# A change to a kernel

A Trainium2 kernel in raw Bass. Each change is traced through the code before it is run; then its result is given, and at the end why.

## The inputs

From the reference program:

~~~python
D_MODEL = 2048
BATCH = 1
SEQ = 256
DEPTH = 2
MEM_LEN = 256
HEAD_DIM = 128
RET_HEADS = 4
RET_WIDTH = RET_HEADS * HEAD_DIM
RET_CHUNK = 128
MLA_HEADS = 4
MLA_NOPE = 128
MLA_ROPE = 64
MLA_V = 128
MLA_Q_RANK = 384
MLA_KV_RANK = 128
MLA_WIDTH = MLA_HEADS * MLA_V
ATTN_BLOCK = 128
MLSTM_HEADS = 4
MLSTM_WIDTH = MLSTM_HEADS * HEAD_DIM
MLSTM_CHUNK = 128
CONV_WIDTH = 4
MEM_HEADS = 4
MEM_WIDTH = MEM_HEADS * HEAD_DIM
MIX_WIDTH = RET_WIDTH + MLA_WIDTH + MLSTM_WIDTH + MEM_WIDTH
ROPE_THETA = 10000.0
LN_EPS = 1e-5
RMS_EPS = 1e-6
DEEPNORM_ALPHA = (2 * DEPTH) ** 0.25
DEEPNORM_BETA = (8 * DEPTH) ** -0.25
IN_SPLITS = (RET_WIDTH, RET_WIDTH, RET_WIDTH,
             MLA_Q_RANK, MLA_KV_RANK, MLA_ROPE,
             MLSTM_WIDTH, MLSTM_WIDTH, MLSTM_WIDTH,
             MLSTM_HEADS, MLSTM_HEADS,
             MEM_WIDTH,
             MIX_WIDTH)
IN_WIDTH = sum(IN_SPLITS)
kernel_name = "hymba_ret_mla_mlstm_deepnorm"
_drawn_inputs = setup_inputs
def setup_inputs(seed: int = 0) -> dict:
    key = jax.random.key(seed)
    ks = jax.random.split(key, 24)
    f32 = jnp.float32
    def nrm(k, shape, std):
        return jax.random.normal(k, shape, f32) * std
    def gain(k, shape):
        return 1.0 + 0.02 * jax.random.normal(k, shape, f32)
    L = DEPTH
    return {
        "x": nrm(ks[0], (BATCH, SEQ, D_MODEL), 1.0),
        "mem": nrm(ks[1], (BATCH, MEM_LEN, D_MODEL), 1.0),
        "positions": jnp.tile(jnp.arange(SEQ, dtype=jnp.int32)[None, :], (BATCH, 1)),
        "w_in": nrm(ks[2], (L, D_MODEL, IN_WIDTH), D_MODEL ** -0.5),
        "ret_norm_g": gain(ks[3], (L, RET_WIDTH)),
        "mla_q_norm_g": gain(ks[4], (L, MLA_Q_RANK)),
        "mla_w_uq": nrm(ks[5], (L, MLA_Q_RANK, MLA_HEADS * (MLA_NOPE + MLA_ROPE)), MLA_Q_RANK ** -0.5),
        "mla_kv_norm_g": gain(ks[6], (L, MLA_KV_RANK)),
        "mla_w_ukv": nrm(ks[7], (L, MLA_KV_RANK, MLA_HEADS * (MLA_NOPE + MLA_V)), MLA_KV_RANK ** -0.5),
        "ml_conv_w": nrm(ks[8], (L, CONV_WIDTH, MLSTM_WIDTH), CONV_WIDTH ** -0.5),
        "ml_conv_b": nrm(ks[9], (L, MLSTM_WIDTH), 0.02),
        "ml_w_q": nrm(ks[10], (L, MLSTM_HEADS, HEAD_DIM, HEAD_DIM), HEAD_DIM ** -0.5),
        "ml_w_k": nrm(ks[11], (L, MLSTM_HEADS, HEAD_DIM, HEAD_DIM), HEAD_DIM ** -0.5),
        "ml_i_bias": nrm(ks[12], (L, MLSTM_HEADS), 0.1),
        "ml_f_bias": jnp.linspace(3.0, 6.0, MLSTM_HEADS, dtype=f32)[None, :] + nrm(ks[13], (L, MLSTM_HEADS), 0.1),
        "ml_skip": gain(ks[14], (L, MLSTM_WIDTH)),
        "ml_norm_g": gain(ks[15], (L, MLSTM_WIDTH)),
        "w_mem_kv": nrm(ks[16], (L, D_MODEL, 2 * MEM_WIDTH), D_MODEL ** -0.5),
        "w_out": nrm(ks[17], (L, MIX_WIDTH, D_MODEL), DEEPNORM_BETA * MIX_WIDTH ** -0.5),
        "ln_g": gain(ks[18], (L, D_MODEL)),
        "ln_b": nrm(ks[19], (L, D_MODEL), 0.02),
    }
def setup_inputs(seed=0):
    import zlib
    import numpy as np
    out = dict(_drawn_inputs(seed))
    spreads = {}
    factors = {'mem': 3.695,
     'ret_norm_g': 8.0,
     'mla_q_norm_g': 8.0,
     'mla_kv_norm_g': 8.0,
     'ml_conv_b': 8.0,
     'ml_i_bias': 64.0,
     'ml_skip': 23.343,
     'ml_norm_g': 8.0,
     'w_mem_kv': 3.553}
    for name, (base, spread) in spreads.items():
        noise = np.random.default_rng([zlib.crc32(name.encode()), seed]).standard_normal(out[name].shape)
        drawn = base * np.exp(spread * noise) if base else spread * noise
        out[name] = __import__('jax').numpy.asarray(drawn.astype(out[name].dtype))
    for name, factor in factors.items():
        out[name] = (out[name] * factor).astype(out[name].dtype)
    return out
~~~

## The kernel

This version passes the check below. Parts that the changes do not touch are left out, as marked.

~~~python
from contextlib import ExitStack
import numpy as np
import concourse.bass as bass
from concourse import mybir
F32 = mybir.dt.float32
F32R = mybir.dt.float32r
I32 = mybir.dt.int32
ALU = mybir.AluOpType
ACT = mybir.ActivationFunctionType
AX = mybir.AxisListType
P = 128
DEPTH = 2
D_MODEL = 2048
SEQ = 256
MEM_LEN = 256
HEADS = 4
HD = 128
NOPE, ROT = 128, 64
QRANK, KVRANK = 384, 128
TAPS = 4
NT = SEQ // P
KT = D_MODEL // P
GROUPS = 4
W = HEADS * HD
# ... lines 25 to 33 left out
_names = ("rq", "rk", "rv", "aq", "akv", "ape", "lx", "lv", "lo", "li", "lf", "cq", "z")
COL = dict(zip(_names, np.concatenate([[0], np.cumsum(_sizes)[:-1]]).tolist()))
AKV_W = 256
SMALL = AKV_W - KVRANK
C_GATE, C_CQ = ROT, ROT + 2 * HEADS
QHEAD = SMALL - C_CQ
# ... lines 40 to 48 stand in the diff
CI = {c[0]: i for i, c in enumerate(CHUNKS)}
OUT0 = CI["out0"]
# ... lines 51 to 53 left out
SPAN = [KT // 2 if layout == "feat" else KT for _, _, layout in CHUNKS]
# ... lines 55 to 64 left out
RING = 5
# ... lines 66 to 74 left out
FR, FM = HD // 2, ROT // 2
# ... lines 76 to 78 left out
def _put(table, slot, *step):
    table.setdefault(slot, []).append(step)
for _j in range(8):
# ... lines 82 to 100 left out
for _j in range(8):
# ... lines 102 to 104 left out
    if _j:
        _put(FIRST_ACT, 2 * _j - 1, "m_hi", _j + 1)
_put(FIRST_ACT, 0, "m_hi", 1)
_put(FIRST_ACT, 44, "rotary", 0)
for _h in range(HEADS):
    _put(ACT_AT, (76, 80, 86, 92)[_h], "mem_exp", _h)
# ... lines 111 to 133 stand in the diff
    _put(LATER_DVE, 21 + 2 * _j, "x_lo", _j)
    _put(FIRST_DVE, 16 + 2 * _j, "x_lo", _j)
# ... lines 136 to 142 stand in the diff
    _put(DVE_AT, (76, 80, 86, 92)[_h], "mem_max", _h)
    _put(DVE_AT, (78, 82, 88, 94)[_h], "mem_norm", _h)
    _put(DVE_AT, 85 + 6 * _h + _h // 2, "lo", "mem_pT", _h)
    _put(DVE_AT, 158 + 6 * _h, "mla_max", _h)
    _put(DVE_AT, 162 + 6 * _h, "mla_norm", _h)
# ... lines 148 to 160 stand in the diff
        (111, "ml_gap", 0), (112, "ml_gap", 1), (119, "ml_gap", 2), (120, "ml_gap", 3),
        (115, "ml_weigh", 0), (117, "ml_weigh", 1), (124, "ml_weigh", 2), (126, "ml_weigh", 3), (126, "skip", 0),
        (127, "ml_out", 0), (128, "ml_out", 1), (132, "ml_out", 2), (134, "ml_out", 3),
        (136, "cell_gate", 0), (137, "cell_gate", 1), (139, "cell_stats", 0), (140, "cell_stats", 1),
        (142, "cell_norm", 0), (144, "cell_norm", 1), (145, "turn", "cell"),
        (137, "q_rope", 0), (138, "q_rope", 1), (139, "turn_rotary", 0),
        (162, "cellT", 0), (168, "cellT", 1),
        (148, "rope_rq", 0), (150, "rope_rq", 1), (152, "turn", "rq"),
# ... lines 169 to 184 stand in the diff
    _put(LATER_ACT, _t, "kept_hi", _n)
    _put(LATER_DVE, _t + 1, "kept_lo", _n)
for _k in range(3):
    _put(ACT_AT, 48 + _k, "wuq", _k)
    _put(DVE_AT, 49 + _k, "lo", "wuq", _k)
_put(ACT_AT, 121, "cqT", 0)
# ... lines 191 to 220 left out
    def __init__(self, sem, per_layer, before=0, step=1):
        self.sem, self.per_layer, self.before, self.step = sem, per_layer, before, step
    def at(self, layer, i):
        return layer * (self.per_layer * self.step) + (self.before + i + 1) * self.step
def build_trunk(nc, a, out):
    ctx = ExitStack()
    with ctx:
        def sb(name, shape, dt=F32):
            return ctx.enter_context(nc.sbuf_tensor(name, shape, dt))
        def signal(name, per_layer, before=0, step=1):
            return Signal(ctx.enter_context(nc.semaphore(name)), per_layer, before, step)
# ... lines 232 to 244 left out
        Y = sb("Y", [P, KT * SEQ])
        raw = sb("raw", [P, RAW, 2 * 512])
        hi, lo = sb("hi", [P, RING, 512], F32R), sb("lo", [P, RING, 512], F32R)
# ... lines 248 to 258 left out
        B, Br = zip(*(row_of[i] for i in range(10)))
# ... lines 260 to 285 left out
        heads = lambda buf: buf[:, 0:1024].rearrange("p (h t) -> p h t", h=HEADS)
# ... lines 287 to 295 left out
        cell = B[5][:, 0:1024].rearrange("p (i w) -> p i w", i=NT)
# ... lines 297 to 313 left out
        yT = Y[:, :].rearrange("p (k t) -> p k t", k=KT)
        junk = tmp
        turn_from = {"c": B[7][:, 0:1024], "cell": B[5][:, 0:1024], "rq": Y[:, 1024:2048], "rk": Y[:, 2048:3072],
                     "ret": Y[:, 0:1024]}
        squares = {"c": B[8][:, 0:1024], "cell": B[6][:, 0:1024], "rq": Y[:, 0:1024], "rk": Y[:, 3072:4096],
                   "ret": B[7][:, 0:1024]}
        turn_to = {"c": B[7][:, 0:1024], "cell": B[5][:, 0:1024], "rq": B[0][:, 0:1024], "rk": B[8][:, 0:1024],
                   "ret": B[8][:, 0:1024]}
        squares["rot"], turn_to["rot"] = B[3][:, 0:6 * P], B[8][:, 0:6 * P]
# ... lines 323 to 328 stand in the diff
            return turn_to[name].rearrange("p (a i j r) -> p j i a r", a=4, i=NT, j=4)[:, j]
        early = [Br[i][:, :].rearrange("p (a k t) -> p a k t", a=2, k=2) for i in (1, 2, 3, 0)]
        def y_part(part, j):
            if j < len(early):
                return early[j][:, part, :, :]
            return (xh, xl)[part][:, OUT_ORDER[2 * j]:OUT_ORDER[2 * j] + 2, :]
# ... lines 335 to 337 left out
        acc = ctx.enter_context(nc.psum_tensor("acc", [P, 2, 2, 512], F32))
        work = ctx.enter_context(nc.psum_tensor("work", [P, NBANK, 512], F32))
        raw_full = [signal(f"raw_full{s}", PAIRS // RAW, step=16) for s in range(RAW)]
        hi_done = signal("hi_done", SLOTS)
# ... lines 342 to 348 stand in the diff
        bank_read = [signal(f"bank_read{b}", 0, before=1) for b in range(NBANK)]
        memb_in = [signal(f"mem_in{q}", 0, step=16) for q in range(len(MEM_PIECES))]
# ... lines 351 to 358 left out
        angles, tables = signal("angles", 0), signal("tables", 0)
# ... lines 360 to 365 left out
        x_hi, x_lo = signal("x_hi", 8), signal("x_lo", 8)
        y_hi, y_lo = signal("y_hi", 8), signal("y_lo", 8)
# ... lines 368 to 384 left out
        ret_var, ret_pow = signal("ret_var", 2), signal("ret_pow", 2)
        ln_var, ln_mean, ln_pow = signal("ln_var", 1), signal("ln_mean", 1), signal("ln_pow", 1)
        ln_done = signal("ln_done", 1)
        gated = signal("gated", 8)
        roped = signal("roped", 4)
        squared = {n: signal(f"squared_{n}", 2 if n[:3] in ("mem", "mla") else 1) for n in TURNS}
        turn_out = {n: signal(f"turn_out_{n}", 1, step=16) for n in TURNS}
        turn_in = {n: signal(f"turn_in_{n}", 1, step=64) for n in TURNS}
        rotary_turned = signal("rotary_turned", 2)
        c_scaled, keys_turned = signal("c_scaled", 2), signal("keys_turned", 2)
# ... lines 395 to 401 left out
        def wait_turned(eng, l, name):
            eng.wait_ge(turn_in[name].sem, turn_in[name].at(l, 0))
        def stand_alone(eng):
            eng.sem_inc(alone.sem, 1)
# ... lines 406 to 420 left out
        def wait_read(eng, l, *jobs):
            last = {}
            for job in jobs:
                b, u = bank_of(l, job)
                last[b] = max(u, last.get(b, 0))
            for b, u in last.items():
                eng.wait_ge(bank_read[b].sem, bank_read[b].at(0, u))
        def free_bank(l, *job):
            return bank_read[bank_of(l, job)[0]].sem
        def wait_chunk(eng, l, c):
            eng.wait_ge(tile_used.sem, tile_used.at(l, SLOT_AT[c + 1] - 1))
        def acc_turn(l, c):
            return divmod(l * LAST + c, 2)
        def wait_acc_free(eng, l, c):
            n, p = acc_turn(l, c)
            eng.wait_ge(acc_read[p].sem, acc_read[p].at(0, 2 * n - 1))
        def wait_acc_read(eng, l, c, halves=2):
            n, p = acc_turn(l, c)
            eng.wait_ge(acc_read[p].sem, acc_read[p].at(0, 2 * n + halves - 1))
        def acc_sem(l, name):
# ... lines 441 to 456 stand in the diff
                    place[:, 2304:3072].rearrange("p (k t) -> p k t", k=3))
        uq_low = (Yr[:, 1024:3328].rearrange("p (k h e) -> p k h e", k=3, h=HEADS),
                  Br[8][:, 0:768].rearrange("p (k t) -> p k t", k=3))
        def operand(l, name, i):
# ... lines 461 to 467 left out
            if name == "ckvT":
# ... lines 469 to 475 stand in the diff
        block = ctx.enter_context(nc.Block())
        def load_x(eng, cb):
            eng.dma_start(X[:, :, cb * 512:(cb + 1) * 512],
                          a["x"][:, cb * 512:(cb + 1) * 512].rearrange("(i p) n -> p i n", p=P))\
                .then_inc(x_in[cb].sem, 16)
# ... lines 481 to 488 left out
        def _(sp):
            for l in range(DEPTH):
                for m in range(PAIRS):
# ... lines 492 to 494 left out
                    src = a["w"][l:l + 1, at:at + 2 * P * w].rearrange("o (p n) -> p (o n)", p=P)
                    if l == 0 and m == 0:
                        sp.dma_start(raw[:, 0, 0:w], src[:, 0:w]).then_inc(raw_head.sem, 16)
                        sp.dma_start(raw[:, 0, w:2 * w], src[:, w:2 * w]).then_inc(raw_full[0].sem, 16)
                    else:
                        sp.dma_start(raw[:, m % RAW, 0:2 * w], src).then_inc(raw_full[m % RAW].sem, 16)
# ... lines 501 to 505 left out
                    if l == 0 and m in (5, 6, 7, 8):
                        q = m - 5
                        sp.dma_start(Y[:, q * 1024:(q + 1) * 1024], a["x_t"][:, q * 1024:(q + 1) * 1024])\
# ... lines 509 to 511 left out
                        sp.dma_start(freq[:, :], a["freq"]).then_inc(rotary_in.sem, 16)
                    if l == 0 and m == 14:
# ... lines 514 to 522 stand in the diff
                    if m == 22:
                        if l == 0:
                            sp.wait_ge(x_lo.sem, x_lo.at(0, 7))
                        else:
                            sp.wait_ge(y_lo.sem, y_lo.at(l - 1, 7))
                        sp.dma_start(Y[:, 0:1024], a["wukv"][l:l + 1, :].rearrange("o (p n) -> p (o n)", p=P))\
# ... lines 529 to 536 stand in the diff
                        sp.wait_ge(scan_done.sem, scan_done.at(l, 0))
                        sp.dma_start(a["mrow"], row[1]).then_inc(mrow_out.sem, 16)
# ... lines 539 to 543 left out
                    if m in TURN_OUT_AT:
                        name = TURN_OUT_AT[m]
                        sp.wait_ge(squared[name].sem, squared[name].at(l, squared[name].per_layer - 1))
                        sp.dma_start(a["turn"][TURNS.index(name), :, 0:TURN_COLS[name]], squares[name]).then_inc(turn_out[name].sem, 16)
# ... lines 548 to 553 stand in the diff
                            wait_job(sp, l, ("mla_qn", 1))
                        n = TURN_COLS[name] // 4
                        for b in range(4):
                            sp.dma_start(turn_to[name][b * 32:(b + 1) * 32, :].rearrange("c (a n) -> c a n", a=4),
                                         a["turn"][TURNS.index(name), :, b * n:(b + 1) * n]
                                         .rearrange("(a c) n -> c a n", a=4)).then_inc(turn_in[name].sem, 16)
                    if l == DEPTH - 1 and m in (130, 132, 134, 136):
                        q = (m - 130) // 2
                        sp.wait_ge(gated.sem, gated.at(l, 7))
# ... lines 563 to 566 left out
                    if l == DEPTH - 1 and m == 140:
                        sp.wait_ge(y_lo.sem, y_lo.at(l, 7))
# ... lines 569 to 587 left out
        def _(pool):
# ... lines 589 to 611 left out
        def _(act):
# ... lines 613 to 621 left out
            def m_hi(n):
                k, part = mem_part(n)
                q = max(q for q, (first, _) in enumerate(MEM_PIECES) if first <= k.start)
                act.wait_ge(memb_in[q].sem, 16)
                act.activation(mh[:, k, :], part, ACT.Copy).then_inc(mem_hi.sem, 1)
            m_hi(0)
            for l in range(DEPTH):
# ... lines 629 to 635 left out
                def rotary(_):
# ... lines 637 to 639 left out
                    act.activation(sin[:, 1, :, :], angle[:, 0, :, :], ACT.Sin).then_inc(tables.sem, 1)
# ... lines 641 to 652 left out
                def y_hi_(j):
# ... lines 654 to 658 left out
                    act.wait_ge(gated.sem, gated.at(l, j))
                    act.activation(y_part(0, j), yT[:, k:k + 2, :], ACT.Copy).then_inc(y_hi.sem, 1)
# ... lines 661 to 666 left out
                def hi_of(name):
                    def go(i):
# ... lines 669 to 673 left out
                        elif name == "wuq":
                            act.wait_ge(mlaw_in.sem, mlaw_in.at(l, 1))
# ... lines 676 to 693 stand in the diff
                       .then_inc(lo_part.sem, 1)
                def mem_exp(h):
# ... lines 696 to 709 left out
                def silu_conv(q):
# ... lines 711 to 714 left out
                def akv(i):
                    wait_chunk(act, l, CI["akv"])
# ... lines 717 to 724 left out
                def aq(i):
                    wait_chunk(act, l, CI["aq"])
# ... lines 727 to 740 left out
                def ml_fold(_):
                    wait_job(act, l, ("ml_fold", 0))
                    act.wait_ge(conv_done.sem, conv_done.at(l, 0))
                    act.activation(qk[:, :, :], bank(l, ("ml_fold", 0)).rearrange("p (h d) -> p h d", h=HEADS), ACT.Copy)\
                       .then_inc(free_bank(l, "ml_fold", 0), 1)
# ... lines 746 to 755 left out
                def lv(i):
                    wait_chunk(act, l, CI["lv"])
                    act.wait_ge(ones_done.sem, ones_done.at(l, 0))
                    act.activation(lv1[:, i, :, 0:HD], A(l, "lv", i).rearrange("p (h e) -> p h e", h=HEADS), ACT.Copy)\
                       .then_inc(acc_sem(l, "lv"), 1)
                def lo_(i):
                    wait_chunk(act, l, CI["lo"])
                    act.activation(sigo[:, i, :], A(l, "lo", i), ACT.Sigmoid).then_inc(acc_sem(l, "lo"), 1)
                def rv_(i):
                    wait_chunk(act, l, CI["rv"])
                    if i == 0:
                        act.wait_ge(turn_out["cell"].sem, turn_out["cell"].at(l, 0))
                    act.activation(rv[:, i, :], A(l, "rv", i), ACT.Copy).then_inc(acc_sem(l, "rv"), 1)
                def kpeT(_):
                    wait_turned(act, l, "rot")
# ... lines 771 to 778 left out
                def qrT_(_):
                    wait_turned(act, l, "rot")
                    act.activation(qrT[:, :, :].rearrange("p j (i a r) -> p (j i) a r", i=NT, a=4), rot_blocks[:, 0:4], ACT.Copy)\
                       .then_inc(rotary_turned.sem, 1)
                def rkT_(i):
                    wait_turned(act, l, "rk")
                    act.activation(rkT[:, :, i * P:(i + 1) * P].rearrange("p j (a r) -> p j a r", a=4),
# ... lines 786 to 793 stand in the diff
                         "ml_q": pair("ml_q", lqT), "ml_fold": ml_fold, "softplus": softplus,
                         "gate_floor": gate_floor, "ml_decay": ml_decay, "lv": lv, "lo": lo_, "rv": rv_,
                         "kpeT": kpeT, "mla_kn": pair("mla_kn", knT), "mla_qn": pair("mla_qn", qnT),
                         "mla_v": mla_v, "qrT": qrT_, "rkT": rkT_, "silu": silu, "kept_hi": kept_hi_}
# ... lines 798 to 826 left out
        def _(pe):
            pe.sem_inc(tile_used.sem, RING)
# ... lines 829 to 831 left out
            for l in range(DEPTH):
# ... lines 833 to 837 left out
                def turn(dst, src):
# ... lines 839 to 855 left out
                def mem_scores(h):
                    if h == 0:
                        pe.wait_ge(kq_split.sem, kq_split.at(l, 3))
# ... lines 859 to 872 left out
                def mem_out(q):
                    wait_acc_read(pe, l, CI["memv"])
# ... lines 875 to 883 left out
                def ml_fold(_):
# ... lines 885 to 889 left out
                def ml_q(q):
# ... lines 891 to 920 left out
                def ml_scores(h):
                    if h == 0:
                        wait_read(pe, l, ("ml_q", 0), ("ml_q", 1))
                    causal_scores(take("ml_scores", h), xcT, lqT, h).then_inc(job_done.sem, 1)
# ... lines 925 to 973 left out
                def mla_out(q):
                    wait_read(pe, l, ("mla_v", 0), ("mla_v", 1))
                    wait_turned(pe, l, f"mla{q}")
# ... lines 977 to 985 left out
                def ret_scores(h):
                    if h == 0:
                        wait_turned(pe, l, "rq")
# ... lines 989 to 994 left out
                def ret_out(q):
                    wait_acc_read(pe, l, CI["rv"])
# ... lines 997 to 1011 left out
                for t in range(SLOTS):
# ... lines 1013 to 1024 left out
                    if l == 0 and name == "memv" and k and k in [first for first, _ in MEM_PARTS]:
                        pe.wait_ge(mem_lo.sem, [first for first, _ in MEM_PARTS].index(k) + 1)
                    if l == 0 and t == 0:
                        for h in range(2):
                            part = slice(h * w // 2, (h + 1) * w // 2)
# ... lines 1030 to 1047 left out
                            for i in range(NT):
                                m = pe.matmul(acc[:, p, i, part], ah[:, i * P:(i + 1) * P], lo[:, s, part],
# ... lines 1050 to 1057 stand in the diff
                    if layout == "tok":
                        for i in range(NT):
                            o, q = acc[:, p, i, 0:w], slice(i * P, (i + 1) * P)
                            pe.matmul(o, ah[:, q], hi[:, s, 0:w], start=k == 0, stop=False, skip_group_check=name == "memv")
                            pe.matmul(o, al[:, q], hi[:, s, 0:w], start=False, stop=False, skip_group_check=name == "memv")
# ... lines 1063 to 1115 left out
        def _(dve):
# ... lines 1117 to 1120 left out
            for p in range(2):
                dve.sem_inc(acc_read[p].sem, 2)
            for b in range(NBANK):
                dve.sem_inc(bank_read[b].sem, 1)
            dve.sem_inc(lo_done.sem, 2 * RAW)
# ... lines 1126 to 1138 left out
            def m_lo(n):
                k, part = mem_part(n)
                dve.wait_ge(mem_hi.sem, n + 1)
                dve.tensor_tensor(ml[:, k, :], part, mh[:, k, :].bitcast(F32), ALU.subtract).then_inc(mem_lo.sem, 1)
# ... lines 1143 to 1155 left out
            for l in range(DEPTH):
                def angles_(n):
                    turns, magic = 1.0 / (2.0 * np.pi), 12582912.0
                    if n == 0:
                        dve.wait_ge(rotary_in.sem, 2 * 16)
                        link(dve.tensor_copy(rinv[:, 0, :], pos[:, :]))
                        for i in range(NT):
                            last = dve.tensor_scalar(turn1[:, i, :], freq[:, :], rinv[:, 0, i:i + 1], None, ALU.mult)
# ... lines 1164 to 1169 left out
                    if n in (4, 5, 6):
                        src = turn1.unsqueeze(1).to_broadcast([P, 2, NT, FR + FM]) if n == 4 else angle
# ... lines 1172 to 1175 left out
                def x_lo_(j):
                    dve.wait_ge(x_hi.sem, x_hi.at(l, j))
                    src, part = xT0[:, j, :].rearrange("p (k t) -> p k t", k=2), xh[:, 2 * j:2 * j + 2, :].bitcast(F32)
                    if l:
# ... lines 1180 to 1187 left out
                        src = tmp[:, :].rearrange("p (k t) -> p k t", k=2)
# ... lines 1189 to 1208 left out
                def y_lo_(j):
                    k = OUT_ORDER[2 * j]
                    dve.wait_ge(y_hi.sem, y_hi.at(l, j))
                    dve.tensor_tensor(y_part(1, j), yT[:, k:k + 2, :], y_part(0, j).bitcast(F32),
                                      ALU.subtract).then_inc(y_lo.sem, 1)
                def memv(i):
                    wait_chunk(dve, l, CI["memv"])
                    src, part, rest, free = operand(l, "memv", i)
                    link(dve.tensor_copy(part, src))
                    dve.tensor_tensor(rest, src, part.bitcast(F32), ALU.subtract).then_inc(free, 1)
                def lo_of(name, i):
                    dve.wait_ge(hi_part.sem, hi_part.at(l, HI_STEPS.index((name, i))))
                    src, part, rest, free = operand(l, name, i)
                    dve.tensor_tensor(rest, src, part.bitcast(F32), ALU.subtract).then_inc(free, 1)
                def turn_head(name, h):
                    dve.wait_ge(prob_done.sem, prob_done.at(l, h + (HEADS if name == "mla" else 0)))
                    group = f"{name}{h // 2}"
                    dve.transpose(squares[group].rearrange("p (b g n r) -> p g n b r", b=4, g=2, r=32)[:, h % 2],
                                  prob[:, h % 2, 0:TRI].rearrange("p (n b c) -> p n b c", n=3, b=4))\
                       .then_inc(squared[group].sem, 1)
# ... lines 1229 to 1247 left out
                def conv(s):
                    if s == 0:
# ... lines 1250 to 1252 left out
                        wait_joined(dve, l, "lx", 1)
# ... lines 1254 to 1265 left out
                def turn_rotary(_):
# ... lines 1267 to 1270 left out
                    dve.transpose(to[:, 4:6], krr[:, :, :].rearrange("p i (b c) -> p i b c", b=4)).then_inc(squared["rot"].sem, 1)
# ... lines 1272 to 1277 left out
                def ckv(_):
                    dve.wait_ge(rms_done.sem, rms_done.at(l, 0))
                    for i in range(NT):
                        dve.tensor_scalar(cqn[:, i, QRANK:QRANK + KVRANK], A(l, "akv", i)[:, 0:KVRANK], rms[:, 0, i:i + 1],
                                          None, ALU.mult).then_inc(acc_sem(l, "akv"), 1)
                def cqn_(i):
                    dve.wait_ge(rms_done.sem, rms_done.at(l, 1))
                    dve.tensor_scalar(cqn[:, i, 0:QHEAD], small[:, i, C_CQ:SMALL], rms[:, 1, i:i + 1], None, ALU.mult)
                    dve.tensor_scalar(cqn[:, i, QHEAD:QRANK], A(l, "aq", i)[:, 0:QRANK - QHEAD], rms[:, 1, i:i + 1],
                                      None, ALU.mult).then_inc(acc_sem(l, "aq"), 1)
                    if i:
                        wait_acc_read(dve, l, CI["aq"])
                        wait_acc_read(dve, l, CI["akv"])
                def turn(name):
                    if name == "cell":
                        dve.wait_ge(cell_done.sem, cell_done.at(l, 0))
                    if name == "rq":
# ... lines 1295 to 1303 stand in the diff
                        src = small[:, i, 0:ROT].rearrange("p (a f) -> p a f", a=2)
                        t1 = tmp[:, i * P:i * P + ROT].rearrange("p (a f) -> p a f", a=2)
                        t2 = tmp[:, i * P + ROT:i * P + P].rearrange("p (a f) -> p a f", a=2)
                        dve.tensor_tensor(t1, src, cos[:, i, FR:].unsqueeze(1).to_broadcast([P, 2, FM]), ALU.mult)
                        link(dve.tensor_tensor(t2, src[:, ::-1, :], sin[:, :, i, FR:], ALU.mult))
# ... lines 1309 to 1314 left out
                def gates(_):
                    wait_job(dve, l, ("gateT", 0), ("ml_fold", 0))
# ... lines 1317 to 1320 left out
                    dve.sem_inc(free_bank(l, "gateT", 0), 1)
# ... lines 1322 to 1329 left out
                def skip(_):
                    wait_job(dve, l, ("ml_scores", HEADS - 1))
# ... lines 1332 to 1347 left out
                def ml_gap(h):
# ... lines 1349 to 1352 left out
                    if h >= 2:
                        wait_read(dve, l, ("ml_scores", h - 2))
# ... lines 1355 to 1359 left out
                def ml_weigh(h):
                    wait_job(dve, l, ("ml_scores", h), *([("ml_out", h - 2)] if h >= 2 else []))
                    dve.wait_ge(decay_done.sem, decay_done.at(l, h))
                    dve.scalar_tensor_tensor(probT[:, h % 2, 0:TRI], bank(l, ("ml_scores", h))[:, 0:TRI], HEAD_SCALE,
                                             gap[:, h % 2, :], ALU.mult, ALU.mult).then_inc(free_bank(l, "ml_scores", h), 1)
                def ml_out(h):
                    wait_job(dve, l, ("ml_out", h), ("ml_scores", HEADS - 1))
# ... lines 1367 to 1375 left out
                def cell_gate(i):
                    wait_acc_read(dve, l, CI["lo"])
# ... lines 1378 to 1402 left out
                            m = dve.scalar_tensor_tensor(o, turned_block("cell", h)[:, i], cols[:, C_MLG + h:C_MLG + h + 1], o,
                                                         ALU.mult, ALU.add)
# ... lines 1405 to 1450 left out
                def ret_stats(q):
# ... lines 1452 to 1460 left out
                def ret_norm(q):
# ... lines 1462 to 1476 left out
                def gate(g, i):
                    dve.wait_ge(silu_done.sem, silu_done.at(l, 2 * (3 - g) + i))
                    if g == 0:
                        wait_turned(dve, l, "ret")
# ... lines 1481 to 1483 left out
                                m = dve.scalar_tensor_tensor(y, turned_block("ret", h)[:, n], cols[:, C_RETG + h:C_RETG + h + 1],
                                                             y, ALU.mult, ALU.mult)
                        m.then_inc(gated.sem, 1)
                        return
                    src = {3: memo, 2: mls, 1: mlao}[g]
# ... lines 1489 to 1493 left out
                    dve.tensor_tensor(y, y, src[:, 2 * i:2 * i + 2, :], ALU.mult).then_inc(gated.sem, 1)
                def residual(c, *only):
# ... lines 1496 to 1499 left out
                    for i in only or range(NT):
                        xc = X[:, i, OUTCOL[c]:OUTCOL[c] + w]
                        dve.scalar_tensor_tensor(xc, xc, ALPHA, A(l, name, i)[:, 0:w], ALU.mult, ALU.add)\
                           .then_inc(acc_sem(l, name), 1)
# ... lines 1504 to 1532 left out
            for i in range(NT):
# ... lines 1534 to 1559 left out
                else:
                    for b in range(BY_MATMUL):
                        scale(b * w).then_inc(gained.sem, 1)
                    for n in range(BY_MATMUL * w, D_MODEL, w):
                        link(scale(n))
                        dve.wait_ge(ln_pow.sem, ln_pow.at(l, i))
# ... lines 1566 to 1585 stand in the diff
    f = np.float64
    k, q = np.arange(P)[:, None], np.arange(SEQ)[None, :]
# ... lines 1588 to 1598 left out
def kernel(**inputs):
# ... lines 1600 to 1637 left out
    for name, v in arrays.items():
        v = np.ascontiguousarray(v)
        maps[f"in_{name}"] = v
        args[name] = nc.dram_tensor(f"in_{name}", v.shape, mybir.dt.from_np(v.dtype), kind="ExternalInput").ap()
    args["turn"] = nc.dram_tensor("turn", (len(TURNS), P, 4 * SEQ), F32, kind="Internal").ap()
    args["mrow"] = nc.dram_tensor("mrow", (HEADS, SEQ), F32, kind="Internal").ap()
# ... lines 1644 to 1647 left out
~~~

## The check

Each version is built for the chip and then run in the instruction-level simulator with its race detector on. The run must end, and the outputs must be finite and agree with the reference within bounds. A version can fail by a data race, a semaphore race, a deadlock, NaN or inf, wrong values, a read of memory that it has not written, or a refusal by the build. The simulator fills memory that was never written with NaN and refuses most reads of bytes that still belong to an earlier tile.

## Change 1, to the kernel above

~~~diff
--- before.py
+++ after.py
@@ -40,9 +40,10 @@
 FEAT = W // 2
 def _halves(*names):
     return [(f"{n}{q}", FEAT, "feat") for n in names for q in range(2)]
-CHUNKS = [("memv", W, "tok"), *_halves("memk", "lx", "cq"),
+CHUNKS = [("memv", W, "tok"), ("memk", W, "tok"), ("cq", W, "tok"), *_halves("lx"),
           ("akv", AKV_W, "tok"), ("aq", QRANK - QHEAD, "tok"), ("lv", W, "tok"), ("lo", W, "tok"),
-          ("rq", W, "tok"), ("rk", W, "tok"), ("rv", W, "tok"), *_halves("z3_", "z2_", "z1_", "z0_"),
+          ("rq", W, "tok"), ("rk", W, "tok"), ("rv", W, "tok"),
+          ("z3", W, "tok"), ("z2", W, "tok"), ("z1", W, "tok"), *_halves("z0_"),
           ("out0", 512, "tok"), ("out1", 512, "tok"), ("out2", 512, "tok"),
           ("out3", 256, "tok"), ("out4", 256, "tok")]
 NCH = len(CHUNKS)
@@ -111,23 +112,21 @@
     _put(ACT_AT, 84 + 6 * _h + _h // 2, "mem_pT", _h)
     _put(ACT_AT, 160 + 6 * _h, "mla_exp", _h)
 for _s, *_step in [
-        (28, "part", "memk", 0), (36, "part", "memk", 1), (44, "part", "lx", 0), (52, "part", "lx", 1),
-        (60, "part", "cq", 0), (68, "part", "cq", 1),
-        (188, "part", "z3_", 0), (196, "part", "z3_", 1), (204, "part", "z2_", 0), (212, "part", "z2_", 1),
-        (220, "part", "z1_", 0), (228, "part", "z1_", 1), (236, "part", "z0_", 0), (244, "part", "z0_", 1),
-        (30, "memk", 0), (38, "memk", 1),
-        (65, "silu_conv", 0), (66, "silu_conv", 1), (62, "cq", 0), (70, "cq", 1), (84, "akv", 0), (85, "akv", 1),
-        (77, "ml_fold", 0), (93, "ml_q", 0), (94, "ml_q", 1),
+        (60, "part", "lx", 0), (68, "part", "lx", 1),
+        (236, "part", "z0_", 0), (244, "part", "z0_", 1),
+        (50, "memk", 0), (51, "memk", 1),
+        (82, "silu_conv", 0), (83, "silu_conv", 1), (64, "cq", 0), (65, "cq", 1), (84, "akv", 0), (85, "akv", 1),
+        (84, "ml_fold", 0), (93, "ml_q", 0), (94, "ml_q", 1),
         (97, "softplus", 0), (100, "gate_floor", 0), (100, "aq", 0), (101, "aq", 1),
         (111, "ml_decay", 0), (112, "ml_decay", 1), (119, "ml_decay", 2), (120, "ml_decay", 3),
         (116, "lv", 0), (117, "lv", 1), (122, "wukv", 0), (124, "wukv", 1), (126, "ckvT", 0), (132, "lo", 0), (133, "lo", 1),
         (138, "mla_kn", 0), (140, "mla_kn", 1), (141, "mla_qn", 0), (143, "mla_qn", 1),
         (145, "mla_v", 0), (147, "mla_v", 1), (150, "qrT", 0), (151, "kpeT", 0),
         (180, "rv", 0), (181, "rv", 1), (184, "rkT", 0), (186, "rkT", 1),
-        (190, "silu", 3, 0), (198, "silu", 3, 1), (206, "silu", 2, 0), (214, "silu", 2, 1),
-        (222, "silu", 1, 0), (230, "silu", 1, 1), (238, "silu", 0, 0), (246, "silu", 0, 1),
-        (205, "y_hi", 0), (207, "y_hi", 1), (221, "y_hi", 2), (223, "y_hi", 3),
-        (244, "y_hi", 4), (245, "y_hi", 5), (251, "y_hi", 6), (252, "y_hi", 7)]:
+        (208, "silu", 3, 0), (209, "silu", 3, 1), (226, "silu", 2, 0), (227, "silu", 2, 1),
+        (243, "silu", 1, 0), (243, "silu", 1, 1), (245, "silu", 0, 0), (247, "silu", 0, 1),
+        (213, "y_hi", 0), (214, "y_hi", 1), (231, "y_hi", 2), (232, "y_hi", 3),
+        (247, "y_hi", 4), (248, "y_hi", 5), (250, "y_hi", 6), (252, "y_hi", 7)]:
     _put(ACT_AT, _s, *_step)
 DVE_AT = {}
 for _j in range(8):
@@ -136,7 +135,7 @@
     _put(FIRST_DVE, 22 + 2 * _j, "angles", _j)
     if _j > 2:
         _put(FIRST_DVE, 2 * _j - 1, "m_lo", _j + 1)
-    _put(DVE_AT, 54 + _j, "conv", _j)
+    _put(DVE_AT, (70, 71, 72, 73, 74, 75, 77, 79)[_j], "conv", _j)
     _put(LATER_DVE, 225 + 2 * _j, "gain", _j)
     _put(LATER_DVE, 256 + 2 * _j, "offset", _j)
 for _h in range(HEADS):
@@ -148,13 +147,11 @@
     _put(DVE_AT, 163 + 6 * _h, "turn_head", "mla", _h)
 for _s, *_step in [
         (20, "memv", 0), (22, "memv", 1),
-        (29, "joined", "memk", 0), (37, "joined", "memk", 1), (45, "joined", "lx", 0), (53, "joined", "lx", 1),
-        (61, "joined", "cq", 0), (69, "joined", "cq", 1),
-        (189, "joined", "z3_", 0), (197, "joined", "z3_", 1), (205, "joined", "z2_", 0), (213, "joined", "z2_", 1),
-        (221, "joined", "z1_", 0), (229, "joined", "z1_", 1), (237, "joined", "z0_", 0), (245, "joined", "z0_", 1),
+        (36, "turn", "memk"), (52, "turn", "cq"), (196, "turn", "z3"), (213, "turn", "z2"), (229, "turn", "z1"),
+        (61, "joined", "lx", 0), (69, "joined", "lx", 1), (237, "joined", "z0_", 0), (245, "joined", "z0_", 1),
         (99, "mem_out", 0), (110, "mem_out", 1),
         (123, "lo", "wukv", 0), (125, "lo", "wukv", 1), (128, "lo", "ckvT", 0),
-        (31, "lo", "memk", 0), (39, "lo", "memk", 1), (63, "lo", "cq", 0), (71, "lo", "cq", 1),
+        (51, "lo", "memk", 0), (52, "lo", "memk", 1), (65, "lo", "cq", 0), (66, "lo", "cq", 1),
         (86, "rms", 0), (88, "ckv", 0), (89, "kpe_rope", 0),
         (96, "gates", 0), (98, "gate_scan", 0), (100, "ones", 0),
         (102, "rms", 1), (103, "cqn", 0), (104, "cqn", 1), (105, "turn", "c"), (117, "cT", 0), (118, "cT", 1), (109, "gate_cols", 0),
@@ -169,16 +166,19 @@
         (165, "rope_rk", 0), (167, "rope_rk", 1), (170, "turn", "rk"),
         (188, "mla_out", 0), (200, "mla_out", 1),
         (193, "ret_weigh", 0), (195, "ret_weigh", 1), (203, "ret_weigh", 2), (205, "ret_weigh", 3),
-        (202, "ret_stats", 0), (204, "ret_norm", 0), (212, "ret_stats", 1), (214, "ret_norm", 1), (215, "turn", "ret"),
-        (192, "gate", 3, 0), (200, "gate", 3, 1), (208, "gate", 2, 0), (216, "gate", 2, 1),
-        (224, "gate", 1, 0), (232, "gate", 1, 1), (240, "gate", 0, 0), (248, "gate", 0, 1),
-        (206, "y_lo", 0), (208, "y_lo", 1), (222, "y_lo", 2), (224, "y_lo", 3),
-        (244, "y_lo", 4), (245, "y_lo", 5), (251, "y_lo", 6), (252, "y_lo", 7)]:
+        (202, "ret_stats", 0), (204, "ret_norm", 0), (212, "ret_stats", 1), (214, "ret_norm", 1), (216, "turn", "ret"),
+        (210, "gate", 3, 0), (211, "gate", 3, 1), (228, "gate", 2, 0), (230, "gate", 2, 1),
+        (245, "gate", 1, 0), (246, "gate", 1, 1), (247, "gate", 0, 0), (249, "gate", 0, 1),
+        (214, "y_lo", 0), (215, "y_lo", 1), (232, "y_lo", 2), (233, "y_lo", 3),
+        (248, "y_lo", 4), (249, "y_lo", 5), (251, "y_lo", 6), (253, "y_lo", 7)]:
     _put(DVE_AT, _s, *_step)
-TURNS = ("c", "cell", "rq", "rk", "ret", "rot", "mla0", "mla1")
+TURNS = ("c", "cell", "rq", "rk", "ret", "rot", "mla0", "mla1", "memk", "cq", "z3", "z2", "z1")
 TURN_COLS = {n: 6 * P if n == "rot" or n[:3] == "mla" else 4 * SEQ for n in TURNS}
-TURN_OUT_AT = {74: "rot", 57: "c", 77: "cell", 81: "rq", 89: "mla0", 90: "rk", 95: "mla1", 112: "ret"}
-TURN_IN_AT = {76: "rot", 59: "c", 79: "cell", 83: "rq", 92: "mla0", 93: "rk", 98: "mla1", 114: "ret"}
+READ_FROM_ACC = ("memk", "cq", "z3", "z2", "z1")
+TURN_OUT_AT = {23: "memk", 30: "cq", 57: "c", 74: "rot", 77: "cell", 81: "rq", 89: "mla0", 90: "rk", 95: "mla1",
+               102: "z3", 111: "z2", 112: "ret", 119: "z1"}
+TURN_IN_AT = {26: "memk", 33: "cq", 59: "c", 76: "rot", 79: "cell", 83: "rq", 92: "mla0", 93: "rk", 98: "mla1",
+              105: "z3", 114: "z2", 116: "ret", 122: "z1"}
 KEPT_PAIRS = (4, 5, 6, 7, 0, 1, 2, 3)
 KEPT_SLOTS = (270, 272, 274, 278, 280, 282, 284, 286)
 for _n, _t in enumerate(KEPT_SLOTS):
@@ -323,6 +323,14 @@
         rot_blocks = turn_to["rot"].rearrange("p (a n r) -> p n a r", a=4, n=6)
         squares["mla0"], turn_to["mla0"] = Y[:, 1024:1024 + 6 * P], Y[:, 0:6 * P]
         squares["mla1"], turn_to["mla1"] = Y[:, 2048:2048 + 6 * P], B[7][:, 0:6 * P]
+        for g in (3, 2, 1):
+            squares[f"z{g}"], turn_to[f"z{g}"] = Y[:, g * 1024:(g + 1) * 1024], B[5][:, 0:1024]
+        squares["memk"], turn_to["memk"] = B[8][:, 0:1024], B[7][:, 0:1024]
+        squares["cq"], turn_to["cq"] = B[5][:, 0:1024], B[4][:, 0:1024]
+        def turned_tokens(name, i):
+            return turn_to[name].rearrange("p (a i j r) -> p i j a r", a=4, i=NT, j=4)[:, i]
+        def by_square(buf, i):
+            return buf[:, :, i * P:(i + 1) * P].rearrange("p j (a r) -> p j a r", a=4)
         def turned_head(name, h):
             return turn_to[f"{name}{h // 2}"].rearrange("p (a g n r) -> p g n a r", a=4, g=2, r=32)[:, h % 2]
         def turned_block(name, j):
@@ -342,7 +350,7 @@
         lo_done = signal("lo_done", SLOTS, before=2 * RAW)
         tile_used = signal("tile_used", SLOTS, before=RING)
         acc_read = [signal(f"acc_read{p}", 0, before=2) for p in range(2)]
-        joined, lo_part = signal("joined", 14), signal("lo_part", 14)
+        joined, lo_part = signal("joined", 4), signal("lo_part", 4)
         kq_split = signal("kq_split", 4)
         silu_done = signal("silu_done", 8)
         job_done = signal("job_done", 0)
@@ -441,16 +449,13 @@
             return acc_read[acc_turn(l, CI[name])[1]].sem
         def A(l, name, i):
             return acc[:, acc_turn(l, CI[name])[1], i, :]
-        JOINED = [("memk", 0), ("memk", 1), ("lx", 0), ("lx", 1), ("cq", 0), ("cq", 1),
-                  *((f"z{g}_", q) for g in (3, 2, 1, 0) for q in range(2))]
+        JOINED = [("lx", 0), ("lx", 1), ("z0_", 0), ("z0_", 1)]
         def wait_joined(eng, l, name, q):
             eng.wait_ge(joined.sem, joined.at(l, JOINED.index((name, q))))
         def sums(name, q):
             if name == "lx":
                 return LX[:, 2 * q:2 * q + 2, PAD:PAD + SEQ]
-            if name[0] == "z":
-                return yT[:, 4 * int(name[1]) + 2 * q:4 * int(name[1]) + 2 * q + 2, :]
-            return heads({"memk": B[8], "cq": B[5]}[name])[:, 2 * q:2 * q + 2, :]
+            return yT[:, 2 * q:2 * q + 2, :]
         def uq_high(l):
             place = Xr[:, :] if l == 0 else mm[:, KT // 2:, :, :].rearrange("p k a t -> p (k a t)")
             return (place[:, 0:2304].rearrange("p (k h e) -> p k h e", k=3, h=HEADS),
@@ -469,7 +474,7 @@
                 return cT[:, 3, :], ckvp[0], ckvp[1], kv_split.sem
             if name in ("memk", "cq"):
                 h, rest = {"memk": mKT, "cq": cQT}[name]
-                return sums(name, i), h[:, 2 * i:2 * i + 2, :], rest[:, 2 * i:2 * i + 2, :], kq_split.sem
+                return turned_tokens(name, i), by_square(h, i), by_square(rest, i), kq_split.sem
             if name == "mem_pT":
                 return bank(l, (name, i)), pTh[:, i % 2, :], pTl[:, i % 2, :], free_bank(l, name, i)
             return A(l, "memv", i), mV[0][:, i, :], mV[1][:, i, :], acc_sem(l, "memv")
@@ -514,9 +519,9 @@
                         sp.dma_start(ident, a["ident"]).then_inc(ident_in.sem, 16)
                     if l == 0 and m == 16:
                         sp.dma_start(const[:, :], a["const"]).then_inc(const_in.sem, 16)
-                    if l == 0 and m in (99, 101, 103, 105):
+                    if l == 0 and m in (118, 120, 124, 126):
                         wait_job(sp, l, ("mla_qn", 1))
-                        load_x(sp, (m - 99) // 2)
+                        load_x(sp, (118, 120, 124, 126).index(m))
                     if m == 20:
                         sp.dma_start(B[6][:, 0:1024], a["lw"][l:l + 1, :].rearrange("o (p n) -> p (o n)", p=P))\
                           .then_inc(lw_in.sem, 16)
@@ -529,8 +534,8 @@
                           .then_inc(mlaw_in.sem, 16)
                         sp.dma_start(Y[:, 1024:3328], a["wuq"][l:l + 1, :].rearrange("o (p n) -> p (o n)", p=P))\
                           .then_inc(mlaw_in.sem, 16)
-                    if l == 1 and m == 32:
-                        wait_chunk(sp, l, CI["memk1"])
+                    if l == 1 and m == 36:
+                        wait_chunk(sp, l, CI["memk"])
                         sp.dma_start(gb0_place[:, :], a["gb"][0:1, :].partition_broadcast(P).rearrange("p o n -> p (o n)"))\
                           .then_inc(gb0_in.sem, 16)
                     if m == 54:
@@ -548,6 +553,8 @@
                     if m in TURN_IN_AT:
                         name = TURN_IN_AT[m]
                         sp.wait_ge(turn_out[name].sem, turn_out[name].at(l, 0))
+                        if name in ("z2", "z1"):
+                            sp.wait_ge(gated.sem, gated.at(l, 1 if name == "z2" else 3))
                         if name == "mla1":
                             wait_job(sp, l, ("mla_scores", HEADS - 1))
                         if name == "rot":
@@ -676,18 +683,13 @@
                         elif name in ("ckvT", "cqT"):
                             act.wait_ge(c_scaled.sem, c_scaled.at(l, 1))
                         else:
-                            wait_joined(act, l, name, i)
+                            wait_turned(act, l, name)
                         src, part, _, _ = operand(l, name, i)
                         act.activation(part, src, ACT.Copy).then_inc(hi_part.sem, 1)
                     return go
                 def part_(name, q):
                     c = CI[f"{name}{q}"]
                     wait_chunk(act, l, c)
-                    if (name, q) == ("z3_", 0):
-                        wait_read(act, l, ("ml_scores", 3))
-                        act.wait_ge(turn_out["rk"].sem, turn_out["rk"].at(l, 0))
-                    if (name, q) == ("z2_", 0):
-                        act.wait_ge(squared["rk"].sem, squared["rk"].at(l, 0))
                     if (name, q) == ("z0_", 0):
                         act.wait_ge(squared["ret"].sem, squared["ret"].at(l, 0))
                     act.activation(sums(name, q), acc[:, acc_turn(l, c)[1], :, SEQ:2 * SEQ], ACT.Copy)\
@@ -786,8 +788,13 @@
                                    turn_to["rk"].rearrange("p (a i j r) -> p i j a r", a=4, i=NT, j=4)[:, i],
                                    ACT.Copy).then_inc(keys_turned.sem, 1)
                 def silu(g, i):
-                    wait_joined(act, l, f"z{g}_", i)
-                    act.activation(sums(f"z{g}_", i), sums(f"z{g}_", i), ACT.Silu).then_inc(silu_done.sem, 1)
+                    if g == 0:
+                        wait_joined(act, l, "z0_", i)
+                        act.activation(sums("z0_", i), sums("z0_", i), ACT.Silu).then_inc(silu_done.sem, 1)
+                        return
+                    wait_turned(act, l, f"z{g}")
+                    act.activation(by_square(yT[:, 4 * g:4 * g + 4, :], i), turned_tokens(f"z{g}", i), ACT.Silu)\
+                       .then_inc(silu_done.sem, 1)
                 steps = {"m_hi": m_hi, "normalise": normalise, "rotary": rotary, "x_hi": x_hi_, "y_hi": y_hi_, "memk": hi_of("memk"), "wukv": hi_of("wukv"), "ckvT": hi_of("ckvT"), "wuq": hi_of("wuq"), "cqT": hi_of("cqT"),
                          "cq": hi_of("cq"), "part": part_, "mem_exp": mem_exp, "mem_pT": hi_of("mem_pT"),
                          "mla_exp": mla_exp, "silu_conv": silu_conv, "akv": akv, "aq": aq,
@@ -1050,8 +1057,8 @@
                                               start=False, stop=False, skip_group_check=True)
                         m.then_inc(tile_used.sem, 1)
                         continue
-                    if name == "lx0" and k % 2 == 0:
-                        pe.wait_ge(x_lo.sem, x_lo.at(l, k + 1))
+                    if name == "cq" and k % 2 == 0:
+                        pe.wait_ge(x_lo.sem, x_lo.at(l, k // 2))
                     if c == OUT0 and k % 2 == 0:
                         pe.wait_ge(y_lo.sem, y_lo.at(l, k // 2))
                     pe.wait_ge(hi_done.sem, hi_done.at(l, t))
@@ -1295,9 +1302,20 @@
                         wait_job(dve, l, ("mla_v", 1))
                     if name == "ret":
                         dve.wait_ge(ret_normed.sem, ret_normed.at(l, 0))
+                    if name in READ_FROM_ACC:
+                        wait_chunk(dve, l, CI[name])
+                    if name == "cq":
+                        dve.wait_ge(tables.sem, 1)
+                    if name[0] == "z":
+                        last = {"z3": "rk", "z2": "mla1", "z1": "mla0"}[name]
+                        dve.wait_ge(turn_out[last].sem, turn_out[last].at(l, 0))
+                    src = acc[:, acc_turn(l, CI[name])[1], :, :].rearrange("p i n -> p (i n)") if name in READ_FROM_ACC \
+                        else turn_from[name]
                     dve.transpose(squares[name].rearrange("p (b k r) -> p k b r", b=4, r=32),
-                                  turn_from[name].rearrange("p (k b c) -> p k b c", b=4, c=32))\
-                       .then_inc(squared[name].sem, 1)
+                                  src.rearrange("p (k b c) -> p k b c", b=4, c=32)).then_inc(squared[name].sem, 1)
+                    if name in READ_FROM_ACC:
+                        dve.wait_ge(squared[name].sem, squared[name].at(l, 0))
+                        dve.sem_inc(acc_sem(l, name), 2)
                 def kpe_rope(_):
                     dve.wait_ge(tables.sem, 1)
                     for i in range(NT):
@@ -1566,20 +1584,22 @@
                         close(n, n + w)
 def stream_columns(name, w):
     r = lambda at, n: list(range(at, at + n))
-    if name[:4] == "memk":
-        return r(int(name[4:]) * FEAT, FEAT)
+    if name == "memk":
+        return r(0, W)
     if name == "memv":
         return r(W, W)
     if name == "akv":
         return r(COL["akv"], KVRANK + ROT) + r(COL["li"], 2 * HEADS) + r(COL["aq"], QHEAD)
     if name == "aq":
         return r(COL["aq"] + QHEAD, QRANK - QHEAD)
+    if name in ("z3", "z2", "z1"):
+        return r(COL["z"] + int(name[1]) * W, W)
     if name[0] == "z":
         return r(COL["z"] + int(name[1]) * W + int(name[3]) * FEAT, FEAT)
     if name[:3] == "out":
         c = int(name[3:])
         return r(OUTCOL[c], w)
-    if name[:2] in ("lx", "cq"):
+    if name[:2] == "lx":
         return r(COL[name[:2]] + int(name[2]) * FEAT, FEAT)
     return r(COL[name], W)
 def constants():
~~~

### Trace

1. The diff, hunk by hunk.
 - CHUNKS: memk, cq, z3, z2, z1 become whole "tok" chunks. Only lx and z0_ stay "feat". 27 chunks become 22.
 - ACT_AT: `part` stays for lx and z0_ only. memk, cq, silu_conv, ml_fold, silu and y_hi move.
 - DVE_AT: conv moves; five `turn` steps are added (memk 36, cq 52, z3 196, z2 213, z1 229); lo, gate and y_lo move.
 - TURNS gains five names; TURN_OUT_AT and TURN_IN_AT gain m values; READ_FROM_ACC is new.
 - squares and turn_to gain memk (B[8] to B[7]), cq (B[5] to B[4]), z3/z2/z1 (Y quarters to B[5]). Two view helpers are added.
 - `joined` and `lo_part` go to 4 per layer; JOINED, sums and operand follow.
 - SP: x loads move to m 118..126, gb0 to m 36; turn-in of z2 and z1 waits on `gated`.
 - ACT: hi_of waits for turned data, two waits leave part_, silu reads turned tokens.
 - PE: the x_lo wait moves to cq. DVE `turn` reads acc. stream_columns follows the names.

2. Slots. Tok spans 16 and feat spans 8, so memv is 0-15, memk 16-31, cq 32-47, lx0 48-55, lx1 56-63, akv 64-79. Further on z3 is 176-191, z2 192-207, z1 208-223, z0_0 224-231, z0_1 232-239, out0 240. The totals are unchanged (two feat equal one tok), so akv and everything from aq to rv keep their slots.

3. Does any accumulator parity get reused before it is read? lx0 (c=3) starts at 48 and needs memk, whose turn is at 36. lx1 (56) needs cq, turned at 52. z1 (208) needs z3 at 196, z0_0 (224) needs z2 at 213, z0_1 (232) needs z1 at 229. Each turn slot is at least the chunk's last slot plus RING=5. The release `dve.sem_inc(acc_sem(l, name), 2)` follows `dve.wait_ge(squared[name].sem, squared[name].at(l, 0))`, so it follows the completed read. Closed.

4. x_lo for cq: tile k belongs to pair k // 2, and `x_lo.at(l, k // 2)` is tested at even k. First trip k=0 waits 1 of layer 0, last k=14 waits 8. Closed.

5. The new turns, memk in layer 0. Who increments `squared["memk"]`, and how often? The step table holds `(36, "turn", "memk")` once. That call issues one `dve.transpose(...)` with `.then_inc(squared[name].sem, 1)`. The release afterwards increments acc_read, not squared. So layer 0 brings this semaphore to 1.

6. What does the store wait for? At m=23, name is "memk" and SP executes `sp.wait_ge(squared[name].sem, squared[name].at(l, squared[name].per_layer - 1))`. The signal is built by the unchanged line `signal(f"squared_{n}", 2 if n[:3] in ("mem", "mla") else 1) for n in TURNS`. For n = "memk", n[:3] is "mem", so per_layer is 2. With before=0 and step=1, at(0, 1) = 0*2 + (0+1+1)*1 = 2.

7. Could another instruction supply the second increment? `turn_head` increments `squared[f"{name}{h // 2}"]`, which gives mla0 or mla1; that is twice each, and matches per_layer 2. No group it forms is called "memk". `turn_rotary` increments squared["rot"]. The printed `turn` is the only place that increments `squared["memk"]`, and its second execution for memk is in layer 1. The semaphore therefore stands at 1 while SP waits for 2.

8. Does layer 1's turn ever arrive? SP streams all weights: `sp.dma_start(raw[:, m % RAW, 0:2 * w], src)` for m = 24 onward comes after the blocked wait in its queue. Pairs beyond 23 of layer 0 are never loaded, so slots 48 and up are never converted. DVE cannot reach layer 1, slot 36. ACT stops too, by `wait_turned(act, l, name)` for memk at 50 at the latest. This closes a cycle: SP waits for DVE's second turn, DVE waits for data from SP. No schedule avoids it.

9. Are the other four new names affected? "cq", "z3", "z2", "z1" do not start with "mem" or "mla", so per_layer is 1, at(l, 0) is one increment per layer, and each turn supplies one. Only memk is wrong. TURN_COLS tests only "mla" and "rot", so memk's width of 1024 is right.

10. Space for z turns. z3 writes Y[3072:4096], which was rk's square; the wait on turn_out["rk"] covers it. z2 writes Y[2048:3072] after turn_out["mla1"], z1 writes Y[1024:2048] after turn_out["mla0"]. B[5] is reloaded for z2 after gated at(l,1) and for z1 after at(l,3), which follow the silu reads. Closed.

11. Gate against silu: silu(3, 0) now covers tokens 0-127 of four heads, while `src[:, 2 * i:2 * i + 2, :]` in gate takes two heads over all tokens. gate(3, 0) waits explicitly for silu(3, 0) only. Is silu(3, 1), slot 209, ordered before the gate at 210? It would be through the hi conversion of slot 210 if both engines place steps alike around the conversions; those loop lines are left out. The place is a possible race, but lies far beyond slot 48 and is never reached.

12. Also unseen: HI_STEPS, the PE job table for ml_fold, and the earlier contents of B[4] and B[7]. None of them can raise squared_memk by one in layer 0.

13. Ranking. The wait at m=23 of layer 0 needs 2 and receives 1. It is certain on every schedule and is met before the doubtful gate order. The Trainium skill's page on debugging hangs lists an unsatisfiable set of semaphore waits among the usual causes of a kernel-level hang, which is this case. The forecast is that the run stops with SP waiting on squared_memk.

Verdict before the run: it deadlocks (chance of passing: 3 in 100).

### Result

The version deadlocked.

~~~text
DeadlockException: Deadlock detected!
simulate(): machine quiescent with 11 timeline(s) still parked — deadlock:
  Core 0: SP waits for DVE, DVE waits for ACT, ACT waits for SP.
  Core 0: SP is stuck at I-115 (DMACopy, kernel.py:552): squared_memk (Sem207) is 1 and must be >= 2. DVE I-10690 (StreamTranspose, kernel.py:1314) would add 1, but comes 966 instructions after I-9188, where DVE is stuck.
  Core 0: DVE is stuck at I-9188 (EventSemaphore, just before kernel.py:1144): hi_done (Sem104) is 48 and must be >= 49. ACT I-1109 (Activation, kernel.py:817) would add 1, but comes 1 instruction after I-1108, where ACT is stuck; 559 more instructions would add to it.
  Core 0: ACT is stuck at I-1108 (EventSemaphore, just before kernel.py:817): raw_full0 (Sem100) is 96 and must be >= 112. SP I-117 (DMACopy, kernel.py:505) would add 16, but comes 1 instruction after I-115, where SP is stuck; 69 more instructions would add to it.
  Core 0: PE is stuck at I-3363 (EventSemaphore, just before kernel.py:1082): hi_done (Sem104) is 48 and must be >=
~~~

## Trying a fix

Steps 5 to 8 found this: SP at I-115 (kernel.py:552) needs squared_memk at 2 and reads 1, because `n[:3] in ("mem", "mla")` gives the added name "memk" two increments per layer. The name in TURNS set it off; the count must be one.

~~~diff
--- before.py
+++ after.py
@@ -396,5 +396,5 @@
         gated = signal("gated", 8)
         roped = signal("roped", 4)
-        squared = {n: signal(f"squared_{n}", 2 if n[:3] in ("mem", "mla") else 1) for n in TURNS}
+        squared = {n: signal(f"squared_{n}", 2 if n[:3] == "mla" else 1) for n in TURNS}
         turn_out = {n: signal(f"turn_out_{n}", 1, step=16) for n in TURNS}
         turn_in = {n: signal(f"turn_in_{n}", 1, step=64) for n in TURNS}
~~~

The store of memk now waits for 1 in layer 0 and 2 in layer 1, which its one transpose per layer supplies; the release in `turn` uses the same count. mla0 and mla1 keep two, and no other name changes. Slots past 48 now run for the first time, so the gate order of step 11 and the reuse of B[4], B[5], B[7] and B[8] are the remaining risk. The gate order is likely held by the hi conversions. Chance of passing: 85 in 100.

The patched version passed the check.

The run confirms the count: one transpose per layer of memk now meets its target, and the kernel ran to its end with outputs within bounds. The patch cures the fault and gives up no part of the change. The pass does not say what orders the gate of step 11; that the hi conversions hold it was a guess at left-out loop lines. The patched version was not run on a chip.

## Why change 1 failed

The rule: a wait for at least a count can end only if increments that do not themselves depend on that wait bring the semaphore to the count. Here the second increment came from the turn of layer 1, which lay behind the wait of layer 0. Before the change the prefix test was harmless, because no name in TURNS began with "mem", and mla0 and mla1 each receive two `turn_head` increments. A chip would hang too (not run): the Trainium skill's page "Debugging Trainium Hangs" names unsatisfiable semaphore waits as a usual cause.

The trace in hindsight. The forecast of the trace was right, and steps 5 to 8 decided it. The reported cycle passes through ACT, which step 8 leaves out when it closes the cycle.

Step 1 is false at "two waits leave part_": three wait lines go, `wait_read` on ml_scores 3, `turn_out["rk"]` and `squared["rk"]`. The `wait_read` is not followed up in the trace; the patched version passes without it.

Step 11's possible race of silu(3, 1) at 209 against gate(3, 0) at 210 concerns lines that the patched version leaves as they were, and the simulator reported no race there. The loop lines that it rested on are left out. Step 12 also rested on unseen lines; the reported value 1 bears it out.

To carry over. When a name is added to a list whose semaphore counts are chosen by a name prefix, evaluate that choice for each new name and compare the per-layer count with the increments its producer really issues.
